# A change to a kernel

A Trainium2 kernel in raw Bass. Each change is traced through the code before it is run; then its result is given, and at the end why.

## The inputs

From the reference program:

~~~python
D_MODEL = 1024
BATCH = 1
SEQ = 256
DEPTH = 2
N_A = DEPTH // 2
N_B = DEPTH - N_A
H_A = 16
NOPE_A = 64
ROPE_A = 32
V_A = 64
Q_LORA = 768
KV_LORA = 256
WIDTH_A = H_A * V_A
QBLOCK = 128
H_B = 16
HD_B = 64
WIDTH_B = H_B * HD_B
MOBA_BLOCK = 256
MOBA_TOPK = 3
QCHUNK = 8
THETA = 10000.0
LN_EPS = 1e-5
RMS_EPS = 1e-6
ALPHA = (2 * DEPTH) ** 0.25
BETA = (8 * DEPTH) ** (-0.25)
DEPTH_2 = 1
EPS = 1e-6
GRID_W = 64
D_MIX = D_MODEL
GLA_HEADS = 4
GLA_DK = 64
GLA_DV = 128
GLA_KEY_WIDTH = GLA_HEADS * GLA_DK
GLA_WIDTH = GLA_HEADS * GLA_DV
GLA_GATE_RANK = 16
GLA_GATE_NORM = 16.0
GLA_CHUNK = 64
ATT_HEADS = 8
ATT_KV_HEADS = 2
ATT_HEAD_DIM = 64
ATT_WIDTH = ATT_HEADS * ATT_HEAD_DIM
ATT_KV_WIDTH = ATT_KV_HEADS * ATT_HEAD_DIM
Q_BLOCK = 128
ROPE_THETA = 10000.0
N_GROUPS = 8
EXPERTS_PER_GROUP = 8
N_EXPERTS = N_GROUPS * EXPERTS_PER_GROUP
TOP_K = 2
D_EXPERT = 512
MOE_BLOCK = 128
D_IN = 2336
_drawn_inputs = setup_inputs
def setup_inputs(seed=0):
    out = dict(first_inputs(seed))
    for name, value in second_inputs(seed + 1).items():
        if name != "x":
            out[name + "_2"] = value
    return out
def setup_inputs(seed=0):
    import zlib
    import numpy as np
    out = dict(_drawn_inputs(seed))
    spreads = {}
    factors = {'mla_q_norm': 8.0,
     'mla_kv_norm': 8.0,
     'gla_up_fwd_bias_2': 3.324,
     'gla_up_bwd_bias_2': 2.951,
     'gla_out_gain_2': 6.815,
     'q_norm_gain_2': 3.028,
     'k_norm_gain_2': 4.171,
     'att_out_gain_2': 3.177,
     'norm2_gain_2': 2.891,
     'b_group_2': 6.954,
     'b_expert_2': 8.0,
     'final_gain_2': 2.834}
    for name, (base, spread) in spreads.items():
        noise = np.random.default_rng([zlib.crc32(name.encode()), seed]).standard_normal(out[name].shape)
        drawn = base * np.exp(spread * noise) if base else spread * noise
        out[name] = __import__('jax').numpy.asarray(drawn.astype(out[name].dtype))
    for name, factor in factors.items():
        out[name] = (out[name] * factor).astype(out[name].dtype)
    return out
~~~

## The kernel

This version passes the check below. Parts that the changes do not touch are left out, as marked.

~~~python
from contextlib import ExitStack
import numpy as np
import concourse.bass as bass
from concourse import mybir
ALU = mybir.AluOpType
ACT = mybir.ActivationFunctionType
AX = mybir.AxisListType
F32 = mybir.dt.float32
F32R = mybir.dt.float32r
BF16 = mybir.dt.bfloat16
I32 = mybir.dt.int32
P = 128
D = 1024
SEQ = 256
TILES = SEQ // P
KD = D // P
H = 16
# ... lines 18 to 20 left out
HD = 64
# ... lines 22 to 28 left out
CHUNK = 64
NCHUNK = SEQ // CHUNK
QH, KVH = 8, 2
# ... lines 32 to 42 left out
SLOT = 4096
LAG = 2
BLOCKS = (
# ... lines 46 to 55 left out
JOBS = []
# ... lines 57 to 66 left out
JOB = {job: n for n, job in enumerate(JOBS)}
def block_of(job):
    name, b, _ = job
    first = min(i for i, x in enumerate(BLOCKS) if x[0] == name)
    return first if name == "mla_w_ukv" else first + b
LAST_JOB = [max(n for n, job in enumerate(JOBS) if block_of(job) == b) for b in range(len(BLOCKS))]
SPLIT = [n for n, block in enumerate(BLOCKS) if block[0] != "w_out_2"]
HI_AREA = dict(zip(SPLIT, ("ring5", "ring1", "heads", "ring5", "ring1",
                           "query", "ring5", "ring1", "rest", "latents",
                           "ring5", "ring1",
                           "heads", "values", "ring5", "ring1",
# ... lines 78 to 84 stand in the diff
for _n, (_name, _w) in enumerate((("mla", 4), ("ln0t0", 1), ("ln0t1", 1), ("ln1t0", 1), ("ln1t1", 1),
# ... lines 86 to 98 left out
        inv = f(10000.0) ** (-np.arange(0, dim, 2, dtype=f) / f(dim))
# ... lines 100 to 104 left out
    inv = f(10000.0) ** (-np.arange(0, 32, 2, dtype=f) / f(32))
# ... lines 106 to 111 left out
    src, dst = i[:, None], i[None, :]
    same = (src // CHUNK) == (dst // CHUNK)
# ... lines 114 to 130 left out
    at, out = 0, {}
# ... lines 132 to 135 left out
def build(nc, t):
    where, const_cols = const_layout()
    with ExitStack() as ctx:
        def sb(name, shape, dt=F32):
            return ctx.enter_context(nc.sbuf_tensor(name, shape, dt))
        def sem(name):
            return ctx.enter_context(nc.semaphore(name))
        bank = [ctx.enter_context(nc.psum_tensor(f"bank{i}", [P, 512], F32)) for i in range(8)]
        proj_bank = bank[0:2]
        tr_bank = bank[2:4]
        score_bank = [bank[4], bank[5], bank[0], bank[1]]
        out_bank = bank[6:8]
# ... lines 148 to 156 left out
        consts = sb("consts", [P, const_cols])
# ... lines 158 to 160 left out
        xt_hi = shared("xt_hi", [P, KD, SEQ], xt_at)
# ... lines 162 to 164 left out
        def within_spare(name, shape, at, dt=F32):
            return nc.alloc_sbuf_tensor_at(name, shape, dt, offset=spare_at + 4 * at)
        gate = within_spare("gate", [P, TILES, D], 0)
# ... lines 168 to 173 stand in the diff
        z_in = within_spare("z_in", [P, TILES, 32], SLOT + 2560)
        ident_b = within_spare("ident_b", [P, P], SLOT + 2624, BF16)
        causal_b = within_spare("causal_b", [P, P], SLOT + 2688, BF16)
        wide_at = aligned()
        wide = sb("wide", [P, TILES, D])
# ... lines 179 to 196 left out
        small = sb("small", [P, 512])
# ... lines 198 to 212 left out
        ident = const("ident")
        q_t, k_t = qk[:, 0:4096], qk[:, 4096:8192]
        q_a = q_t.rearrange("p (h s) -> p h s", h=H)
        k_a = k_t.rearrange("p (h s) -> p h s", h=H)
        q_b = q_t.rearrange("p (h s) -> p h s", h=H)
        k_b = k_t[:, 0:2048].rearrange("p (h s) -> p h s", h=H // 2)
        ln_row = tmp
        q_g = qk[:, 0:1024].rearrange("p (h s) -> p h s", h=QH // 2)
        k_g = qk[:, 1024:1536].rearrange("p (h s) -> p h s", h=KVH)
# ... lines 222 to 286 left out
        proj_in_sbuf = sem("proj_in_sbuf")
        tr_in_psum = sem("tr_in_psum")
        tr_in_sbuf = sem("tr_in_sbuf")
# ... lines 290 to 298 left out
        scores_in_psum = sem("scores_in_psum")
        max_done = sem("max_done")
        probs_done = sem("probs_done")
# ... lines 302 to 307 stand in the diff
        gla_gated = sem("gla_gated")
# ... lines 309 to 371 left out
        out_stored = sem("out_stored")
# ... lines 373 to 380 stand in the diff
        ALL_SUMS = 4 * (ROUNDS * PASSES - 1)
        UNITS_A = UNITS_B = H * TILES
        UNITS_G = QH * TILES
        UNIT0 = {"a": 0, "b": UNITS_A, "g": UNITS_A + UNITS_B}
        OUT0 = {"a": 0, "b": 4, "g": 8}
# ... lines 386 to 404 stand in the diff
            size, area = BLOCKS[b][1] // 2 * BLOCKS[b][3], HI_AREA[b]
# ... lines 406 to 425 left out
        def turned_part(i):
            return tr_bank[i % 2][:].rearrange("p (t c s) -> p t c s", t=TILES, c=2)
        def quarter_signal(i):
# ... lines 429 to 436 stand in the diff
            x_rows = t["x"].rearrange("b (t p) d -> p (b t) d", p=P)
            w_rows = t["mla_w_in"][0][:, 0:512].rearrange("(c p) n -> p c n", p=P)
            for i in range(4):
                if i < 3:
                    part = (slice(0, 256), slice(256, 512), slice(512, D))[i]
                    sp.dma_start(res[:, :, part], x_rows[:, :, part]).then_inc(x_landed[i], 16)
# ... lines 443 to 600 left out
        def _(pool):
            def scale_gla_heads(r, n):
                pool.wait_ge(rsqrt_done, n + 1)
                for tile in range(TILES):
                    o = wide[:, tile, 0:512]
                    o3 = o.rearrange("p (h d) -> p h d", h=4)
                    nc.gpsimd.tensor_tensor(o3, o3, r[:, 4 * tile:4 * tile + 4].rearrange(
                        "p (h a) -> p h a", a=1).to_broadcast([P, 4, GDV]), ALU.mult).then_inc(gla_normed, 1)
# ... lines 609 to 620 stand in the diff
                for odd in range(2):
                    rows = slice(HD * (1 - odd), HD * (2 - odd))
# ... lines 623 to 636 left out
        def _(act):
# ... lines 638 to 669 left out
            def link(ins):
                chain[0] += 1
                ins.then_inc(act_chain, 1)
                act.wait_ge(act_chain, chain[0])
            def split_hi(b, piece, chunks=range(4)):
                k, w, _, hi = piece_of(b, piece)
                if piece == 0 and chunks[0] == 0:
                    act.wait_ge(block_landed[b % FRONT], 16 * (b // FRONT + 1))
                    earlier = [x for x in SPLIT if x < b and HI_AREA[x] == HI_AREA[b]]
                    if earlier:
                        act.wait_ge(proj_in_psum, LAST_JOB[earlier[-1]] + 1)
                if BLOCKS[b][0] != "w_in_2":
                    last = nc.scalar.copy(hi, w)
                else:
                    n = BLOCKS[b][3]
                    for c in chunks:
                        gain = gain_cols[:, GAIN_N1 + 4 * piece + c:GAIN_N1 + 4 * piece + c + 1]
                        last = nc.scalar.mul(hi[:, n * c:n * c + n], w[:, n * c:n * c + n], gain)
                if chunks[-1] == 3:
                    last.then_inc(hi_ready, 1)
            def split_whole(b):
                for piece in range(2):
                    split_hi(b, piece)
# ... lines 693 to 720 left out
                    n = TR["latents"] + 2 * tile + half
# ... lines 722 to 750 left out
            for n, job in enumerate([("mla_w_ukv", b, tile) for b in range(4) for tile in range(TILES)]):
# ... lines 752 to 762 left out
            def head_squares(u):
                v = var[:, RSQRT["gla"][1]:RSQRT["gla"][1] + 4 * TILES]
                if u == 4:
                    act.wait_ge(gla_summed, 2)
                for n in (2 * u - 8, 2 * u - 7) if 4 <= u < 8 else ():
                    nc.scalar.activation(tmp[:, 1, P * n:P * n + P], wide[:, n // 4, P * (n % 4):P * (n % 4) + P],
                                         ACT.Square, accum_out=v[:, n:n + 1]).then_inc(gla_squared, 1)
                tile = {14: 0, UNITS_G: 1}.get(u)
                if tile is not None:
                    column = RSQRT[f"att{tile}"][1]
# ... lines 773 to 793 stand in the diff
                squares(res[:, tile, :], 16 + n + tile, spare).then_inc(sumsq_done, 1)
                act.wait_ge(sumsq_done, n + tile + 1)
            def stream_hi(name, tile):
                for half in range(2):
                    n = TR[name] + 2 * tile + half
# ... lines 799 to 805 stand in the diff
                nc.scalar.mul(stage[:, index, :], start_job(job)[:], scale).then_inc(proj_in_sbuf, 1)
            stream_hi("x1", 0)
            act.wait_ge(tr_in_psum, TR["k_a"] + 8)
            act.wait_ge(proj_in_sbuf, JOB["mla_w_o", 1, 1] + 1)
# ... lines 810 to 816 left out
            for (_, b, tile), src in drained([("moba_w_kv", b, tile) for b in (2, 3) for tile in range(TILES)], 2):
# ... lines 818 to 822 left out
                src = start_job(("moba_w_in", b, tile))
                nc.scalar.mul(stage[:, n, :], src[:], SCALE_B).then_inc(proj_in_sbuf, 1)
            for b, tile in [(b, tile) for b in (2, 3) for tile in range(TILES)]:
                if (b, tile) == (2, 0):
                    split_whole(block_of(("moba_w_in", 3, 0)))
                if (b, tile) == (2, 1):
                    act.wait_ge(tr_in_psum, TR["q_b"] + 4)
                    split_whole(block_of(("moba_w_o", 0, 0)))
                if (b, tile) == (3, 0):
                    split_whole(block_of(("moba_w_o", 1, 0)))
# ... lines 833 to 840 stand in the diff
# ... lines 841 to 849 left out
                src = start_job(("w_in_2", b, tile))
# ... lines 851 to 874 left out
                src = start_job(("w_in_2", 2, tile))
# ... lines 876 to 891 left out
                src = start_job(("w_in_2", 3, tile))
# ... lines 893 to 895 left out
            for tile in range(TILES):
                src = start_job(("w_in_2", 4, tile))
                nc.scalar.activation(gate[:, tile, 0:512], src[:], ACT.Silu, scale=norm1(tile)).then_inc(
                    proj_in_sbuf, 1)
            nc.scalar.activation(small[:, 194:195], const("ones")[:, 0:1], ACT.Exp)
# ... lines 901 to 907 stand in the diff
                act.wait_ge(proj_in_sbuf, JOB["w_out_2", 1, tile] + 1)
# ... lines 909 to 961 left out
        def _(dve):
            chain = [0]
            def link(ins):
                chain[0] += 1
                ins.then_inc(dve_chain, 1)
                dve.wait_ge(dve_chain, chain[0])
# ... lines 968 to 977 left out
            def drain(dst, gain=None, rows=P, width=512):
                n = tr[0]
                dve.wait_ge(tr_in_psum, n + 1)
                src = tr_bank[n % 2][0:rows, 0:width]
                src = src.rearrange("p (c s) -> p c s", s=P)
                if gain is None:
                    ins = nc.vector.tensor_copy(dst, src)
                else:
                    blocks = width // P
                    ins = nc.vector.tensor_tensor(dst, src, gain.rearrange("p (c a) -> p c a", a=1).to_broadcast(
                        [P, blocks, P]), ALU.mult)
                ins.then_inc(tr_in_sbuf, 1)
                tr[0] += 1
            def drain_split(tile, halves=range(2)):
                for half in halves:
                    n = tr[0]
                    dve.wait_ge(tr_in_psum, n + 1)
                    src = tr_bank[n % 2][:].rearrange("p (c s) -> p c s", s=P)
                    at = (slice(None), slice(4 * half, 4 * half + 4), slice(tile * P, tile * P + P))
                    link(nc.vector.tensor_copy(xt_hi[at], src))
                    nc.vector.tensor_tensor(xt_lo[at], src, xt_hi[at].bitcast(F32), ALU.subtract).then_inc(
                        tr_in_sbuf, 1)
                    tr[0] += 1
# ... lines 1001 to 1009 left out
            def split_lo(b, pieces=(0, 1), chunks=range(4)):
                for piece in pieces:
                    k, w, lo, hi = piece_of(b, piece)
                    dve.wait_ge(hi_ready, k + 1)
                    n = BLOCKS[b][3]
                    if BLOCKS[b][0] != "w_in_2":
                        if len(chunks) < 4:
                            at = slice(n * chunks[0], n * (chunks[-1] + 1))
                            w, lo, hi = w[:, at], lo[:, at], hi[:, at]
                        last = nc.vector.tensor_tensor(lo, w, hi.bitcast(F32), ALU.subtract)
                    else:
                        for c in chunks:
                            gain = gain_cols[:, GAIN_N1 + 4 * piece + c:GAIN_N1 + 4 * piece + c + 1]
                            at = slice(n * c, n * c + n)
                            last = nc.vector.scalar_tensor_tensor(lo[:, at], w[:, at], gain, hi[:, at].bitcast(F32),
                                                                  ALU.mult, ALU.subtract)
                    if chunks[-1] == 3:
                        last.then_inc(split_ready, 1)
# ... lines 1028 to 1062 left out
            nc.vector.tensor_copy(causal_b[:], const("causal")).then_inc(masks_cast, 1)
# ... lines 1064 to 1160 left out
            for n in range(8):
                heads_out(k_a, n, 4, P)
                if n < 5:
# ... lines 1164 to 1200 stand in the diff
                ask(rs, nc.vector.tensor_scalar(variances(rs), small[:, column:column + 1], 1 / D, RMS_EPS,
# ... lines 1202 to 1212 left out
            def layer_norm(layer, tile):
# ... lines 1214 to 1216 left out
                nc.vector.memset(small[:, 142:143], 0.0).then_inc(proj_in_sbuf, 1)
                if tile == 0:
                    dve.wait_ge(ln_landed, 32 * (layer + 1))
# ... lines 1220 to 1222 left out
                nc.vector.scalar_tensor_tensor(res[:, tile, :], res[:, tile, :], r, ln_row[:, 1, :], ALU.mult,
# ... lines 1224 to 1231 stand in the diff
                add_half(name, 1, 0).then_inc(proj_in_sbuf, 1)
                split_lo(second, (0,))
# ... lines 1234 to 1298 left out
            nc.vector.tensor_tensor(router_w[:], router_w[:], gain_cols[:, GAIN_N2:GAIN_N2 + KD].rearrange(
                "p (c a) -> p c a", a=1).to_broadcast([P, KD, NG + NE]), ALU.mult).then_inc(router_scaled, 1)
# ... lines 1301 to 1303 left out
            split_lo(block_of(("moba_w_in", 3, 0)), (1,))
# ... lines 1305 to 1316 stand in the diff
            split_lo(block_of(("w_in_2", 2, 0)))
# ... lines 1318 to 1320 left out
            dve.wait_ge(tr_in_psum, TR["z"] + 1)
# ... lines 1322 to 1407 left out
            def gla_variance():
# ... lines 1409 to 1411 left out
            def att_variance(tile):
                v = variances(f"att{tile}")
                dve.wait_ge(att_squared, tile + 1)
                ask(f"att{tile}", nc.vector.tensor_scalar(v, v, 1 / 512, RMS_EPS, ALU.mult, ALU.add))
# ... lines 1416 to 1422 stand in the diff
            drain_xt(GAIN_MIX, [1])
# ... lines 1424 to 1623 left out
        def _(pe):
            tr = [0]
            def transposes(blocks):
                n = tr[0]
                if n >= 2:
                    pe.wait_ge(tr_in_sbuf, n - 1)
                for i, x in enumerate(blocks):
                    rows, cols = x.shape[0], x.shape[-1]
                    last = nc.tensor.transpose(tr_bank[n % 2][0:cols, P * i:P * i + rows], x, ident[0:rows, 0:rows])
                last.then_inc(tr_in_psum, 1)
                tr[0] += 1
            def transpose_rows(src, tile, half):
                transposes([src[:, tile, P * c:P * c + P] for c in range(4 * half, 4 * half + 4)])
# ... lines 1637 to 1674 left out
                n = JOB["mla_w_ukv", part, tile]
# ... lines 1676 to 1686 left out
            def project_whole(job):
                for piece in range(2):
                    project_piece(job, piece)
            def project_split(name, b):
                for piece in range(2):
                    for tile in range(TILES):
# ... lines 1693 to 1739 stand in the diff
                for _ in range(n):
# ... lines 1741 to 1802 left out
            for n in range(8 + LAG):
                if n < 8:
                    project_keys(n // TILES, n % TILES)
                if n < LAG:
# ... lines 1807 to 1813 stand in the diff
                    pe.wait_ge(tr_in_sbuf, TR["k_a"] + h // 2 + 2)
# ... lines 1815 to 1846 stand in the diff
                xt_ready()
# ... lines 1848 to 1854 left out
            def stream_transposed_at(layer, tile):
# ... lines 1856 to 1862 stand in the diff
# ... lines 1863 to 1867 left out
            for b in range(4):
                for piece in range(2):
                    for tile in range(TILES):
                        project_piece(("moba_w_in", b, tile), piece)
# ... lines 1872 to 1882 stand in the diff
# ... lines 1883 to 1908 left out
                pe.wait_ge(proj_in_sbuf, JOB["w_in_2", 2, tile] + 1)
# ... lines 1910 to 1957 left out
            for tile in range(TILES):
# ... lines 1959 to 1977 left out
                pe.wait_ge(proj_in_sbuf, JOB["w_in_2", 4, tile] + 1)
                for h in range(GH):
                    for way in range(2):
                        last = nc.tensor.matmul(proj_bank[tile][:, GDV * h:GDV * h + GDV],
                                                masked[:, way, P * h:P * h + P],
# ... lines 1983 to 2001 stand in the diff
                pe.wait_ge(proj_in_sbuf, JOB["w_out_2", half, tile] + 1)
# ... lines 2003 to 2215 left out
~~~

## The check

Each version is built for the chip and then run in the instruction-level simulator with its race detector on. The run must end, and the outputs must be finite and agree with the reference within bounds. A version can fail by a data race, a semaphore race, a deadlock, NaN or inf, wrong values, a read of memory that it has not written, or a refusal by the build. The simulator fills memory that was never written with NaN and refuses most reads of bytes that still belong to an earlier tile.

## Change 1, to the kernel above

~~~diff
--- before.py
+++ after.py
@@ -78,7 +78,8 @@
                            "heads", "ring5", "ring1", "ring5",
                            "stage", "ring1",
                            "ring5", "values", "ring1", "ring5", "ring1")))
-MIXED_AT = {18: (0, 0), 23: (0, 1), 31: (1, 0)}
+PAIRS = H
+GATE_TURNED_AT = {7: 0, 11: 1, 15: 2}
 KV_ORDER = [(way, step) for step in range(SEQ // 64 - 1) for way in range(2)]
 RSQRT = {}
 _at = 0
@@ -168,6 +169,8 @@
         probs = within_spare("probs", [P, 4, 256], 2048)
         probs_t = within_spare("probs_t", [P, 2, 256], 3072)
         att_kv = within_spare("att_kv", [P, TILES, 256], 3584)
+        pair_probs = within_spare("pair_probs", [P, 2, 512], 2048)
+        pair_probs_t = within_spare("pair_probs_t", [P, 2, 512], 3072)
         latent_row = within_spare("latent_row", [P, D], 3072)
         xt_lo = within_spare("xt_lo", [P, KD, SEQ], SLOT, F32R)
         rope_g = within_spare("rope_g", [P, 4, 128], SLOT + 2048)
@@ -302,6 +305,9 @@
         out_in_psum = sem("out_in_psum")
         out_drained = sem("out_drained")
         mixed_ready = sem("mixed_ready")
+        inverse_ready = sem("inverse_ready")
+        mixed_hi = sem("mixed_hi")
+        mixed_split = sem("mixed_split")
         gla_squared = sem("gla_squared")
         att_squared = sem("att_squared")
         gla_normed = sem("gla_normed")
@@ -373,8 +379,8 @@
         block = ctx.enter_context(nc.Block())
         TR = {}
         count = 0
-        for name, n in (("x", 4), ("gains", 1), ("latents", 4), ("q_a", 8), ("k_a", 8), ("att_a", 32), ("o_a", 4),
-                        ("x1", 4), ("k_b", 4), ("q_b", 4), ("att_b", 32), ("o_b", 4), ("u", 4),
+        for name, n in (("x", 4), ("gains", 1), ("latents", 4), ("q_a", 8), ("k_a", 8), ("att_a", 16), ("o_a", 4),
+                        ("x1", 4), ("k_b", 4), ("q_b", 4), ("att_b", 16), ("o_b", 4), ("u", 4),
                         ("z", 2), ("gla", 2), ("gqa_q", 2), ("gqa_k", 2), ("att_g", 16), ("mixed", 4), ("routed", 4)):
             TR[name] = count
             count += n
@@ -386,19 +392,30 @@
         def state_of(way, step):
             n = 3 * way + step
             return state[:, n] if n < 4 else state_b[:, n - 4]
-        def unit_of(kind, u):
-            per_tile = QH if kind == "g" else H
-            return u % per_tile, u // per_tile
-        def score_bank_of(kind, u):
-            if kind == "g" or u < H:
-                return score_bank[u % 4]
-            return (score_bank[0], score_bank[1], score_bank[3])[(u - H) % 3]
-        def score_bank_before(kind, u):
-            same = [x for x in range(u) if score_bank_of(kind, x) is score_bank_of(kind, u)]
+        def heads_of(p):
+            return 2 * (p % (PAIRS // 2)), p // (PAIRS // 2)
+        def pair_bank(p):
+            if p < PAIRS // 2:
+                return score_bank[p % 4]
+            return (score_bank[0], score_bank[1], score_bank[3])[(p - PAIRS // 2) % 3]
+        def pair_before(p):
+            same = [x for x in range(p) if pair_bank(x) is pair_bank(p)]
             return same[-1] if same else None
-        def tr_of_unit(kind, u):
-            ahead = 0 if kind == "g" else sum(u > at - 3 for at in MIXED_AT)
-            return TR["att_" + kind] + u + ahead
+        def tr_of_pair(kind, p):
+            return TR["att_" + kind] + p + sum(p > at - 2 for at in GATE_TURNED_AT)
+        def inverse_of(kind, k):
+            a = 416 + 8 * (OUT0[kind] + k)
+            return small[:, a:a + 8]
+        def gate_half(kind, k):
+            tile, half = k // 2, k % 2
+            g = gate[:, tile, 512 * half:512 * half + 512].rearrange("p (h d) -> p h d", h=8)
+            return g, inverse_of(kind, k).rearrange("p (h a) -> p h a", a=1).to_broadcast([P, 8, HD])
+        def mixed_half(k):
+            tile, half = k // 2, k % 2
+            return wide[:, tile, 512 * half:512 * half + 512].rearrange("p (c s) -> p c s", s=P)
+        def mixed_at(k):
+            tile, half = k // 2, k % 2
+            return slice(None), slice(4 * half, 4 * half + 4), slice(tile * P, tile * P + P)
         def slot_of(b):
             return FRONT_SLOT[b % FRONT]
         def hi_of(b, piece):
@@ -429,8 +446,8 @@
             return quarter_landed[i] if i < 3 else block_landed[0]
         def split_ahead(b, n):
             return SPLIT[SPLIT.index(b) + n]
-        def keys_of(kind, tile):
-            return SEQ if kind == "g" else P * (tile + 1)
+        def keys_of(tile):
+            return P * (tile + 1)
         @block.sync
         def _(sp):
             sp.dma_start(consts[:, 0:P], t["consts"][:, 0:P]).then_inc(ident_landed, 16)
@@ -609,12 +626,10 @@
                     pool.wait_ge(gla_normed, tile + 1)
                     nc.gpsimd.tensor_tensor(o, o, gate[:, tile, 0:512], ALU.mult).then_inc(gla_gated, 1)
             def gate_outputs(kind):
-                for n in range(4):
-                    tile, group = n // TILES, n % TILES
-                    half = slice(512 * group, 512 * group + 512)
-                    pool.wait_ge(out_drained, OUT0[kind] + n + 1)
-                    nc.gpsimd.tensor_tensor(wide[:, tile, half], wide[:, tile, half], gate[:, tile, half],
-                                            ALU.mult).then_inc(mixed_ready, 1)
+                for n in range(3):
+                    pool.wait_ge(inverse_ready, OUT0[kind] + n + 1)
+                    g, inv = gate_half(kind, n)
+                    nc.gpsimd.tensor_tensor(g, g, inv, ALU.mult).then_inc(mixed_ready, 1)
             def zero_other_heads():
                 pool.wait_ge(proj_in_psum, JOB["moba_w_in", 0, 1] + 1)
                 pairs = q_b.rearrange("p (c two) s -> p c two s", two=2)
@@ -773,21 +788,37 @@
                     act.wait_ge(out_drained, OUT0["g"] + tile + 1)
                     nc.scalar.activation(tmp[:, 0, 512 * tile:512 * tile + 512], wide[:, tile, 512:1024],
                                          ACT.Square, accum_out=var[:, column:column + 1]).then_inc(att_squared, 1)
-            def softmax_units(kind, units):
-                for u in range(units):
-                    if kind == "g":
-                        head_squares(u)
-                    if kind == "b" and 24 <= u < 28:
-                        split_hi(block_of(("w_in_2", 0, 0)), (u - 24) // 2, range(2 * (u % 2), 2 * (u % 2) + 2))
-                    n = UNIT0[kind] + u
-                    keys = keys_of(kind, unit_of(kind, u)[1])
+            def mixed_to_hi(kind, k):
+                act.wait_ge(out_drained, OUT0[kind] + k + 1)
+                nc.scalar.copy(xt_hi[mixed_at(k)], mixed_half(k)).then_inc(mixed_hi, 1)
+            def softmax_pairs(kind):
+                for p in range(PAIRS):
+                    if kind == "b" and 12 <= p < 14:
+                        for chunks in (range(2), range(2, 4)):
+                            split_hi(block_of(("w_in_2", 0, 0)), p - 12, chunks)
+                    keys = keys_of(heads_of(p)[1])
+                    act.wait_ge(max_done, UNIT0[kind] + 2 * p + 2)
+                    if p >= 2:
+                        act.wait_ge(tr_in_psum, tr_of_pair(kind, p - 2) + 1)
+                    for j in range(2):
+                        n, at = UNIT0[kind] + 2 * p + j, slice(keys * j, keys * j + keys)
+                        nc.scalar.activation(pair_probs[:, p % 2, at], pair_bank(p)[:, at], ACT.Exp,
+                                             bias=neg_max[:, n:n + 1], accum_out=row_sum[:, n:n + 1]).then_inc(
+                            probs_done, 1)
+                    if p in (8, 12):
+                        mixed_to_hi(kind, p // 4 - 2)
+                mixed_to_hi(kind, 2)
+            def softmax_units():
+                for u in range(UNITS_G):
+                    head_squares(u)
+                    n = UNIT0["g"] + u
                     act.wait_ge(max_done, n + 1)
                     if u >= 4:
-                        act.wait_ge(tr_in_psum, tr_of_unit(kind, u - 4) + 1)
-                    nc.scalar.activation(probs[:, u % 4, 0:keys], score_bank_of(kind, u)[:, 0:keys], ACT.Exp,
+                        act.wait_ge(tr_in_psum, TR["att_g"] + u - 4 + 1)
+                    nc.scalar.activation(probs[:, u % 4, :], score_bank[u % 4][:, 0:SEQ], ACT.Exp,
                                          bias=neg_max[:, n:n + 1], accum_out=row_sum[:, n:n + 1]).then_inc(
                         probs_done, 1)
-            softmax_units("a", UNITS_A)
+            softmax_pairs("a")
             load_ln(0)
             def stream_squares(n, tile, spare=tmp[:, 0, :]):
                 act.wait_ge(res_ready, n + tile + 1)
@@ -799,7 +830,9 @@
                     act.wait_ge(tr_in_psum, n + 1)
                     nc.scalar.copy(xt_hi[:, 4 * half:4 * half + 4, tile * P:tile * P + P],
                                    tr_bank[n % 2][:].rearrange("p (c s) -> p c s", s=P)).then_inc(x_hi_drained, 1)
-            split_whole(block_of(("moba_w_kv", 0, 0)))
+            split_hi(block_of(("moba_w_kv", 0, 0)), 0)
+            mixed_to_hi("a", 3)
+            split_hi(block_of(("moba_w_kv", 0, 0)), 1)
             act.wait_ge(out_in_psum, OUT0["a"] + 4)
             split_whole(block_of(("moba_w_kv", 1, 0)))
             def take_heads(job, index, scale=1.0):
@@ -833,8 +866,9 @@
                 src = start_job(("moba_w_in", b, tile))
                 nc.scalar.activation(gate[:, tile, 512 * (b - 2):512 * (b - 1)], src[:], ACT.Silu).then_inc(
                     proj_in_sbuf, 1)
-            softmax_units("b", UNITS_B)
+            softmax_pairs("b")
             load_ln(1)
+            mixed_to_hi("b", 3)
             act.wait_ge(out_in_psum, OUT0["b"] + 4)
             split_whole(block_of(("w_in_2", 1, 0)))
             act.wait_ge(up_zeroed, 1)
@@ -901,7 +935,7 @@
             for tile in range(TILES):
                 act.wait_ge(gla_intra, tile + 1)
                 nc.scalar.copy(wide[:, tile, 0:512], proj_bank[tile][:]).then_inc(gla_copied, 1)
-            softmax_units("g", UNITS_G)
+            softmax_units()
             head_squares(UNITS_G)
             act.wait_ge(gla_gated, 2)
             for tile in range(TILES):
@@ -1164,37 +1198,76 @@
                     half_of_output(n + 1)
             row_sum = small[:, 256:256 + 80]
             neg_max = small[:, 336:336 + 80]
-            inverse = small[:, 416:416 + 80]
-            def attention(kind, units, depth, beside=()):
+            def invert(kind, k):
+                n = UNIT0[kind] + 8 * k
+                dve.wait_ge(probs_done, n + 8)
+                return nc.vector.reciprocal(inverse_of(kind, k), row_sum[:, n:n + 8])
+            def gate_turned(k):
+                drain(mixed_half(k))
+            def gate_multiplied(kind, k):
+                dve.wait_ge(tr_in_sbuf, tr[0])
+                dve.wait_ge(out_in_psum, OUT0[kind] + k + 1)
+                src = out_bank[k % 2][:].rearrange("p (c s) -> p c s", s=P)
+                nc.vector.tensor_tensor(mixed_half(k), src, mixed_half(k), ALU.mult).then_inc(out_drained, 1)
+            def mixed_to_lo(kind, k):
+                dve.wait_ge(mixed_hi, OUT0[kind] + k + 1)
+                nc.vector.tensor_tensor(xt_lo[mixed_at(k)], mixed_half(k), xt_hi[mixed_at(k)].bitcast(F32),
+                                        ALU.subtract).then_inc(mixed_split, 1)
+            def pair_max(kind, p):
+                n, keys = UNIT0[kind] + 2 * p, keys_of(heads_of(p)[1])
+                dve.wait_ge(scores_in_psum, n + 2)
+                nc.vector.tensor_reduce(neg_max[:, n:n + 2],
+                                        pair_bank(p)[:, 0:2 * keys].rearrange("p (h k) -> p h k", h=2),
+                                        AX.X, ALU.max, negate=True).then_inc(max_done, 2)
+            def pair_turned(p):
+                width = 2 * keys_of(heads_of(p)[1])
+                drain(pair_probs_t[:, p % 2, 0:width].rearrange("p (c s) -> p c s", s=P), width=width)
+            def attention_pairs(kind, beside=()):
+                for step in range(PAIRS + 2):
+                    if step < PAIRS:
+                        pair_max(kind, step)
+                    if step == PAIRS + 1:
+                        link(invert(kind, 3))
+                        g, inv = gate_half(kind, 3)
+                        nc.vector.tensor_tensor(g, g, inv, ALU.mult).then_inc(mixed_ready, 1)
+                    if step >= 2:
+                        pair_turned(step - 2)
+                    if step in GATE_TURNED_AT:
+                        gate_turned(GATE_TURNED_AT[step])
+                    if step - 1 in GATE_TURNED_AT:
+                        gate_multiplied(kind, GATE_TURNED_AT[step - 1])
+                    if step - 2 in GATE_TURNED_AT:
+                        mixed_to_lo(kind, GATE_TURNED_AT[step - 2])
+                    if step in (5, 9, 13):
+                        invert(kind, step // 4 - 1).then_inc(inverse_ready, 1)
+                    if step in beside:
+                        beside[step]()
+            def attention(units, depth, beside):
                 for u in range(units + depth + 1):
                     if u < units:
-                        n = UNIT0[kind] + u
+                        n = UNIT0["g"] + u
                         dve.wait_ge(scores_in_psum, n + 1)
-                        nc.vector.tensor_reduce(neg_max[:, n:n + 1],
-                                                score_bank_of(kind, u)[:, 0:keys_of(kind, unit_of(kind, u)[1])],
+                        nc.vector.tensor_reduce(neg_max[:, n:n + 1], score_bank[u % 4][:, 0:SEQ],
                                                 AX.X, ALU.max, negate=True).then_inc(max_done, 1)
                     m = u - depth
                     if 0 <= m < units:
-                        keys = keys_of(kind, unit_of(kind, m)[1])
-                        drain(probs_t[:, m % 2, 0:keys].rearrange("p (c s) -> p c s", s=P), width=keys)
+                        drain(probs_t[:, m % 2, :].rearrange("p (c s) -> p c s", s=P), width=SEQ)
                     if u in beside:
                         beside[u]()
                     m = u - depth - 1
                     if m >= 0 and m % 8 == 7:
                         k = m // 8
-                        sums = row_sum[:, UNIT0[kind] + m - 7:UNIT0[kind] + m + 1]
-                        inv = inverse[:, 8 * (k % 2):8 * (k % 2) + 8]
-                        dve.wait_ge(probs_done, UNIT0[kind] + m + 1)
+                        sums = row_sum[:, UNIT0["g"] + m - 7:UNIT0["g"] + m + 1]
+                        inv = inverse_of("g", k)
+                        dve.wait_ge(probs_done, UNIT0["g"] + m + 1)
                         link(nc.vector.reciprocal(inv, sums))
-                        dve.wait_ge(out_in_psum, OUT0[kind] + k + 1)
-                        tile, group = (k, 1) if kind == "g" else (k // 2, k % 2)
+                        dve.wait_ge(out_in_psum, OUT0["g"] + k + 1)
                         nc.vector.tensor_tensor(
-                            wide[:, tile, 512 * group:512 * group + 512].rearrange("p (h d) -> p h d", h=8),
+                            wide[:, k, 512:1024].rearrange("p (h d) -> p h d", h=8),
                             out_bank[k % 2][:].rearrange("p (h d) -> p h d", h=8),
                             inv.rearrange("p (h a) -> p h a", a=1).to_broadcast([P, 8, HD]), ALU.mult).then_inc(
                                 out_drained, 1)
-            attention("a", UNITS_A, 3, {
-                18: lambda: drain_split(0, [0]), 23: lambda: drain_split(0, [1]), 31: lambda: drain_split(1, [0])})
+            attention_pairs("a")
             def ask_norm1(tile):
                 rs, column = f"norm1t{tile}", 18 + tile
                 dve.wait_ge(sumsq_done, 2 + tile + 1)
@@ -1224,8 +1297,11 @@
                                                ALU.add).then_inc(res_ready, 1)
                 dve.wait_ge(res_ready, 2 * layer + tile + 1)
             def output_side(layer, name, first, second):
+                kind = "ab"[layer]
+                gate_turned(3)
+                gate_multiplied(kind, 3)
                 add_half(name, 0, 0).then_inc(proj_in_sbuf, 1)
-                drain_split(1, [1])
+                mixed_to_lo(kind, 3)
                 first()
                 link(add_half(name, 0, 1))
                 layer_norm(layer, 0)
@@ -1305,12 +1381,10 @@
             split_lo(block_of(("moba_w_o", 0, 0)))
             split_lo(block_of(("moba_w_o", 1, 0)), (0,))
             first_att = block_of(("w_in_2", 0, 0))
-            attention("b", UNITS_B, 3, {
-                18: lambda: drain_split(0, [0]), 23: lambda: drain_split(0, [1]), 31: lambda: drain_split(1, [0]),
-                20: lambda: split_lo(block_of(("moba_w_o", 1, 0)), (1,), range(0, 2)),
-                21: lambda: split_lo(block_of(("moba_w_o", 1, 0)), (1,), range(2, 4)),
-                27: lambda: split_lo(first_att, (0,), range(0, 2)), 28: lambda: split_lo(first_att, (0,), range(2, 4)),
-                29: lambda: split_lo(first_att, (1,), range(0, 2)), 30: lambda: split_lo(first_att, (1,), range(2, 4))})
+            attention_pairs("b", {
+                10: lambda: split_lo(block_of(("moba_w_o", 1, 0)), (1,), range(0, 2)),
+                11: lambda: split_lo(block_of(("moba_w_o", 1, 0)), (1,), range(2, 4)),
+                14: lambda: split_lo(first_att, (0,)), 15: lambda: split_lo(first_att, (1,))})
             nc.vector.memset(up_w, 0.0).then_inc(up_zeroed, 1)
             output_side(1, "moba_w_o", lambda: None, block_of(("w_in_2", 1, 0)))
             ask_norm1(1)
@@ -1416,7 +1490,7 @@
             def att_scaled(tile):
                 nc.vector.tensor_scalar(wide[:, tile, 512:1024], wide[:, tile, 512:1024], rsqrt(f"att{tile}"), None,
                                         ALU.mult).then_inc(mixed_ready, 1)
-            attention("g", UNITS_G, 3, {9: gla_variance, 15: lambda: att_variance(0), 17: lambda: att_scaled(0),
+            attention(UNITS_G, 3, {9: gla_variance, 15: lambda: att_variance(0), 17: lambda: att_scaled(0),
                                         18: lambda: drain_xt(GAIN_MIX, [0])})
             att_variance(1)
             att_scaled(1)
@@ -1693,47 +1767,81 @@
                         project_piece((name, b, tile), piece)
             def xt_ready():
                 pe.wait_ge(tr_in_sbuf, tr[0])
-            def attention(kind, units, depth, scores, values, beside):
+            def attention_pairs(kind, scores, values, last_job, beside):
+                def score(p):
+                    h, tile = heads_of(p)
+                    keys, dst = keys_of(tile), pair_bank(p)
+                    before = pair_before(p)
+                    if before is not None:
+                        pe.wait_ge(probs_done, UNIT0[kind] + 2 * before + 2)
+                    if p == 2:
+                        pe.wait_ge(proj_in_sbuf, JOB[last_job] + 1)
+                    for j in range(2):
+                        lhs, rhs = scores(h + j, tile, keys)
+                        nc.tensor.matmul(dst[:, keys * j:keys * j + keys], lhs, rhs, start=(j == 0), stop=False,
+                                         skip_group_check=True)
+                    nc.tensor.matmul(dst[:, 0:2 * keys].rearrange("p (h k) -> p h k", h=2)[:, :, keys - P:keys],
+                                     ident_b[:], causal_b.rearrange("p (a k) -> p a k", a=1).to_broadcast([P, 2, P]),
+                                     start=False, stop=True, skip_group_check=True).then_inc(scores_in_psum, 2)
+                for step in range(PAIRS + 3):
+                    if step < PAIRS:
+                        score(step)
+                    p = step - 2
+                    if 0 <= p < PAIRS:
+                        pe.wait_ge(probs_done, UNIT0[kind] + 2 * p + 2)
+                        transposes([pair_probs[:, p % 2, P * k:P * k + P]
+                                    for k in range(2 * keys_of(heads_of(p)[1]) // P)])
+                    if step in GATE_TURNED_AT:
+                        gate_transposed(kind, GATE_TURNED_AT[step])
+                    for task in beside.get(step, ()):
+                        task()
+                    p = step - 3
+                    if p >= 0:
+                        h, tile = heads_of(p)
+                        keys = keys_of(tile)
+                        pe.wait_ge(tr_in_sbuf, tr_of_pair(kind, p) + 1)
+                        if p % 4 == 0 and p >= 8:
+                            pe.wait_ge(out_drained, OUT0[kind] + p // 4 - 1)
+                        for k in range(keys // P):
+                            for j in range(2):
+                                at = slice(keys * j + P * k, keys * j + P * k + P)
+                                last = nc.tensor.matmul(
+                                    out_bank[p // 4 % 2][HD * j:HD * j + HD, P * (p % 4):P * (p % 4) + P],
+                                    values(h + j, k), pair_probs_t[:, p % 2, at], start=(k == 0),
+                                    stop=(k == keys // P - 1))
+                        if p % 4 == 3:
+                            last.then_inc(out_in_psum, 1)
+            def gate_transposed(kind, k):
+                pe.wait_ge(mixed_ready, OUT0[kind] + k + 1)
+                transpose_rows(gate, k // 2, k % 2)
+            def attention(units, depth, scores, values, beside):
                 def score(u):
-                    h, tile = unit_of(kind, u)
-                    keys = keys_of(kind, tile)
-                    dst = score_bank_of(kind, u)
+                    dst = score_bank[u % 4]
                     if u >= 4:
-                        pe.wait_ge(probs_done, UNIT0[kind] + score_bank_before(kind, u) + 1)
-                    lhs, rhs = scores(h, tile, keys)
-                    causal = kind != "g"
-                    last = nc.tensor.matmul(dst[:, 0:keys], lhs, rhs, start=True, stop=not causal)
-                    if causal:
-                        last = nc.tensor.matmul(dst[:, keys - P:keys], ident_b[:], causal_b[:],
-                                                start=False, stop=True)
-                    last.then_inc(scores_in_psum, 1)
-                paired = kind == "g"
+                        pe.wait_ge(probs_done, UNIT0["g"] + u - 3)
+                    lhs, rhs = scores(u % QH, u // QH)
+                    nc.tensor.matmul(dst[:, 0:SEQ], lhs, rhs, start=True, stop=True).then_inc(scores_in_psum, 1)
                 for u in range(units + depth + 1):
-                    if u < units and not (paired and u % 2):
+                    if u < units and u % 2 == 0:
                         score(u)
-                        if paired:
-                            score(u + 1)
-                            if u == 2:
-                                pe.wait_ge(tr_in_sbuf, tr[0] - 1)
-                                nc.tensor.matmul(tr_bank[tr[0] % 2][:], ident, consts[:, 0:512], start=True, stop=True)
+                        score(u + 1)
+                        if u == 2:
+                            pe.wait_ge(tr_in_sbuf, tr[0] - 1)
+                            nc.tensor.matmul(tr_bank[tr[0] % 2][:], ident, consts[:, 0:512], start=True, stop=True)
                     m = u - depth
                     if 0 <= m < units:
-                        pe.wait_ge(probs_done, UNIT0[kind] + m + 1)
-                        transposes([probs[:, m % 4, P * k:P * k + P]
-                                    for k in range(keys_of(kind, unit_of(kind, m)[1]) // P)])
+                        pe.wait_ge(probs_done, UNIT0["g"] + m + 1)
+                        transposes([probs[:, m % 4, P * k:P * k + P] for k in range(TILES)])
                     if u in beside:
                         beside[u]()
                     m = u - depth - 1
                     if m >= 0:
-                        h, tile = unit_of(kind, m)
-                        pe.wait_ge(tr_in_sbuf, tr_of_unit(kind, m) + 1)
-                        if m % 8 == 0 and m >= 16:
-                            pe.wait_ge(out_drained, OUT0[kind] + m // 8 - 1)
-                        blocks = keys_of(kind, tile) // P
-                        for k in range(blocks):
+                        h = m % QH
+                        pe.wait_ge(tr_in_sbuf, TR["att_g"] + m + 1)
+                        for k in range(TILES):
                             last = nc.tensor.matmul(out_bank[m // 8 % 2][:, HD * (h % 8):HD * (h % 8) + HD],
                                                     probs_t[:, m % 2, P * k:P * k + P], values(h, k),
-                                                    start=(k == 0), stop=(k == blocks - 1))
+                                                    start=(k == 0), stop=(k == TILES - 1))
                         if m % 8 == 7:
                             last.then_inc(out_in_psum, 1)
             def keep_busy(n):
@@ -1807,7 +1915,6 @@
                     query_heads(8 - LAG + n)
                 else:
                     key_heads(n - LAG)
-            pe.wait_ge(proj_in_sbuf, JOB["mla_w_ukv", 3, 1] + 1)
             pe.wait_ge(masks_cast, 1)
             def scores_a(h, tile, keys):
                 if tile == 0 and h % 4 == 0:
@@ -1815,32 +1922,27 @@
                 return q_a[:, h, tile * P:tile * P + P], k_a[:, h, 0:keys]
             def values_ab(h, k):
                 return val[:, k, HD * h:HD * h + HD]
-            def mixed_transposed(kind, tile, half):
-                pe.wait_ge(mixed_ready, OUT0[kind] + 2 * tile + half + 1)
-                transpose_rows(wide, tile, half)
+            def mixed_to_come(kind, k):
+                return lambda: pe.wait_ge(mixed_split, OUT0[kind] + k + 1)
+            def bank_read(kind, p):
+                return lambda: pe.wait_ge(probs_done, UNIT0[kind] + 2 * p + 2)
             def first_output(kind, name):
-                def begin(b, last_unit):
-                    pe.wait_ge(probs_done, UNIT0[kind] + last_unit + 1)
-                    project_piece((name, b, 0), 0, (0,))
-                def first_half():
-                    pe.wait_ge(tr_in_sbuf, tr_of_unit(kind, 15) + 2)
-                    begin(0, 14)
-                def second_half():
-                    pe.wait_ge(tr_in_sbuf, tr_of_unit(kind, 20) + 2)
-                    project_piece((name, 0, 0), 1, (0,))
                 def part(b, piece, chunk):
                     return lambda: project_piece((name, b, 0), piece, (chunk,))
-                return {18: lambda: mixed_transposed(kind, 0, 0), 20: first_half, 21: part(0, 0, 1), 22: part(0, 0, 2),
-                        23: lambda: mixed_transposed(kind, 0, 1), 24: part(0, 0, 3), 25: second_half,
-                        27: part(0, 1, 1), 28: part(0, 1, 2), 30: part(0, 1, 3),
-                        31: lambda: mixed_transposed(kind, 1, 0), 32: lambda: begin(1, 30),
-                        33: part(1, 0, 1), 34: part(1, 0, 2), 35: part(1, 0, 3)}
+                return {10: (mixed_to_come(kind, 0), bank_read(kind, 6), part(0, 0, 0)),
+                        11: (part(0, 0, 1),), 12: (part(0, 0, 2),), 13: (part(0, 0, 3),),
+                        14: (mixed_to_come(kind, 1), part(0, 1, 0), part(0, 1, 1)),
+                        15: (part(0, 1, 2), part(0, 1, 3)),
+                        16: (bank_read(kind, 13), part(1, 0, 0), part(1, 0, 1)),
+                        17: (part(1, 0, 2),), 18: (part(1, 0, 3),)}
             def rest_of_output(kind, name, following, layer):
                 project_piece((name, 1, 0), 1, (0, 1))
-                mixed_transposed(kind, 1, 1)
+                gate_transposed(kind, 3)
                 project_piece((name, 1, 0), 1, (2, 3))
-                xt_ready()
-                project_whole((name, 0, 1))
+                mixed_to_come(kind, 2)()
+                project_piece((name, 0, 1), 0)
+                mixed_to_come(kind, 3)()
+                project_piece((name, 0, 1), 1)
                 project_piece((name, 1, 1), 0)
                 stream_transposed_at(layer, 0)
                 project_piece((name, 1, 1), 1)
@@ -1856,7 +1958,7 @@
                 pe.wait_ge(res_ready, 2 * layer + tile + 1)
                 for half in range(2):
                     transpose_rows(res, tile, half)
-            attention("a", UNITS_A, 3, scores_a, values_ab, first_output("a", "mla_w_o"))
+            attention_pairs("a", scores_a, values_ab, ("mla_w_ukv", 3, 1), first_output("a", "mla_w_o"))
             rest_of_output("a", "mla_w_o", "moba_w_kv", 0)
             def heads_back(n, roped):
                 pe.wait_ge(heads_roped, roped)
@@ -1872,11 +1974,10 @@
                     for n in (2 * b - 2, 2 * b - 1) if b in (1, 2) and piece == 0 else ():
                         heads_back(n, 13 + n)
             xt_ready()
-            pe.wait_ge(proj_in_sbuf, JOB["moba_w_in", 3, 1] + 1)
             def scores_b(h, tile, keys):
                 return q_b[:, h, tile * P:tile * P + P], k_b[:, h // 2, 0:keys]
             pe.wait_ge(q_b_zeroed, 2)
-            attention("b", UNITS_B, 3, scores_b, values_ab, first_output("b", "moba_w_o"))
+            attention_pairs("b", scores_b, values_ab, ("moba_w_in", 3, 1), first_output("b", "moba_w_o"))
             rest_of_output("b", "moba_w_o", "w_in_2", 1)
             for tile in range(TILES):
                 pe.wait_ge(proj_in_sbuf, JOB["w_in_2", 0, tile] + 1)
@@ -1983,19 +2084,19 @@
                                                 val[:, tile, GDV * h:GDV * h + GDV],
                                                 start=(way == 0), stop=(way == 1))
                 last.then_inc(gla_intra, 1)
-            def scores_g(h, tile, keys):
+            def scores_g(h, tile):
                 if tile == 0 and h == 2:
                     pe.wait_ge(gla_copied, 2)
                 if tile == 0 and h == 4:
                     pe.wait_ge(gla_summed, 2)
                 at = slice(HD * (h % 2), HD * (h % 2) + HD)
-                return q_g[at, h // 2, tile * P:tile * P + P], k_g[at, h // (QH // KVH), 0:keys]
+                return q_g[at, h // 2, tile * P:tile * P + P], k_g[at, h // (QH // KVH), :]
             def mixed_g_transposed(tile):
                 pe.wait_ge(mixed_ready, 8 + tile + 1)
                 pe.wait_ge(gla_gated, tile + 1)
                 for half in range(2):
                     transpose_rows(wide, tile, half)
-            attention("g", UNITS_G, 3, scores_g,
+            attention(UNITS_G, 3, scores_g,
                       lambda h, k: att_kv[:, k, 128 + HD * (h // (QH // KVH)):128 + HD * (h // (QH // KVH)) + HD],
                       {18: lambda: mixed_g_transposed(0)})
             def stream_transposed(tile, half):
~~~

### Trace

**Step 1. The diff in order.**
- Constants: `MIXED_AT` goes; `PAIRS = 16` and `GATE_TURNED_AT = {7: 0, 11: 1, 15: 2}` come.
- SBUF: `pair_probs` at 2048 and `pair_probs_t` at 3072, each [P,2,512], in the spare area.
- Semaphores: `inverse_ready`, `mixed_hi`, `mixed_split` are new.
- `TR`: `att_a` and `att_b` go from 32 to 16.
- Helpers: `heads_of`, `pair_bank`, `pair_before`, `tr_of_pair`, `inverse_of`, `gate_half`, `mixed_half`, `mixed_at`; `keys_of` loses an argument.
- Pool: `gate_outputs` runs three trips, scales `gate` in place, and waits on `inverse_ready`.
- ACT: `mixed_to_hi`, `softmax_pairs`, and a g-only `softmax_units`; new placements around the splits.
- DVE: `attention_pairs`, a g-only `attention`, and a new start of `output_side`.
- PE: `attention_pairs`, `gate_transposed`, a g-only `attention`, `first_output`, `rest_of_output`; the waits on the last job move to p == 2.

**Step 2. Spare-area bytes.** `gate` takes words 0 to 2048, `pair_probs` 2048 to 3072, `pair_probs_t` 3072 to 4096, and `xt_lo` starts at `SLOT` = 4096. The new pair fits exactly. `att_kv` at 3584 overlaps `pair_probs_t`; its visible reader is the third attention. The lines that write it are left out.

**Step 3. Score banks.** Pairs 0 to 7 use banks 4, 5, 0, 1 in turn. Pairs 8 to 15 use 4, 5, 1, 4, 5, 1, 4, 5. `pair_before(8)` is 4, `pair_before(10)` is 7 and `pair_before(15)` is 12; each is waited on through `probs_done`. Bank 0 is last used by pair 6 and bank 1 by pair 13. `bank_read(kind, 6)` and `bank_read(kind, 13)` match these before the two projections.

**Step 4. Does the second head's `start=False` matmul keep its scores?** With j = 0, `start=True` clears the bits of the whole bank over the written quadrants, as the Trainium skill's PSUM page states. Head 1 writes disjoint columns with clear bits and overwrites. The mask matmul then finds the bits set and adds to both heads. For tile 0, keys = 128, it covers columns 0:128 and 128:256; for tile 1 it covers 128:256 and 384:512. These sums are right.

**Step 5. Output matmuls.** Head j goes to partitions 64j to 64j+63, so the two open groups lie in different quadrants, and the k loop accumulates separately. Column block p % 4 of `out_bank[p // 4 % 2]` then holds heads 2c and 2c+1 transposed. `gate_transposed` gives the same layout, and `gate_multiplied` takes one PSUM input and one SBUF input. The bank is refilled at p = 8 only after `out_drained` reaches `OUT0` + 1.

**Step 6. Transpose counter.** At step 7 PE transposes pair 5, then gate 0; DVE runs `pair_turned(5)`, then `gate_turned(0)`. `tr_of_pair` adds one when p > 5, so pair 6 is counted after gate 0. Sixteen pairs and four gate transposes make 20, which equals `att_a` plus `o_a`. The index agrees.

**Step 7. Reuse of `pair_probs` and `pair_probs_t`.** ACT waits for the transpose of pair p − 2 before rewriting its slot. DVE rewrites `pair_probs_t[p % 2]` after the transpose of pair p, which PE issues after the output matmuls of pair p − 2. The Trainium skill says PE matmuls complete in program order, so the rewrite is ordered.

**Step 8. `mixed_hi`, `mixed_split`, `out_drained`, layer a.** ACT calls `mixed_to_hi` for k = 0 after pair 8, for 1 after pair 12, for 2 at the end, and for 3 in the following code. DVE calls `mixed_to_lo` at steps 9, 13, 17 and in `output_side`. That is four increments of each per layer, against targets of `OUT0[kind] + k + 1`. `OUT0["b"]` is 4, so these counts hold in layer b too.

**Step 9. `mixed_ready`.** Pool supplies three increments, and DVE supplies the fourth at step 17 through `nc.vector.tensor_tensor(g, g, inv, ALU.mult).then_inc(mixed_ready, 1)`. Could DVE's come early and stand for one of Pool's? DVE has passed `gate_turned(2)` by then, which needs a PE transpose that waited for the third Pool increment. The total is four per layer, in order.

**Step 10. `inverse_ready`: does it also reach four per layer?** The wait is `pool.wait_ge(inverse_ready, OUT0[kind] + n + 1)` for n in 0, 1, 2. The only increment is in `if step in (5, 9, 13): invert(kind, step // 4 - 1).then_inc(inverse_ready, 1)`, which gives k = 0, 1, 2. The fourth inversion is `link(invert(kind, 3))`, and `link` increments `dve_chain`, not `inverse_ready`.

Layer a: targets 1, 2, 3 are met at steps 5, 9, 13, and the semaphore ends at 3.

Layer b: `OUT0["b"]` = 4, so the targets are 5, 6, 7. DVE's step 5 raises the semaphore from 3 to 4, and Pool's n = 0 is still waiting for 5. The semaphore is declared by this diff, so an unchanged line left out cannot increment it.

**Step 11. Does step 9's increment arrive and merely delay Pool?** PE in layer b at step 7 runs `gate_transposed("b", 0)`, which waits for `mixed_ready` ≥ 5. Layer a left it at 4, and Pool's n = 0 multiply is the next increment. PE stops there.

DVE at step 7 runs `pair_max` for pair 7, `pair_turned(5)`, then `gate_turned(0)`, whose `drain` waits on `tr_in_psum` for the gate transpose that PE has not issued. DVE stops before step 9, the next place that would raise `inverse_ready` to 5.

Pool waits on DVE, DVE on PE and PE on Pool. The cycle is closed on every schedule. Even without it, target 7 is out of reach, since layer b ends at 6.

**Step 12. Remaining places before that point.** `inverse_of` reaches column 496 of 512, inside the old `inverse` span. The `max_done` and `scores_in_psum` increments of 2 are paired with waits of `n + 2` on DVE and `UNIT0[kind] + 2 * p + 2` on ACT. The Trainium skill's overview says compute semaphores go by 1, which leaves a small doubt about a refusal. At p == 2 the moved wait precedes the first score in bank 0 and the first use of `val` at step 3.

**Step 13. Weighing.** Layer a traces cleanly through the printed lines. The fault that is certain is the base of `inverse_ready` in layer b: three increments per layer against a base of four. The forecast is a hang in the second attention at step 7, with Pool at `inverse_ready` ≥ 5, PE at `mixed_ready` ≥ 5 and DVE at the gate transpose. A refusal of increments by 2 is a distant second.

Verdict before the run: it deadlocks (chance of passing: 2 in 100).

### Result

The version deadlocked.

~~~text
DeadlockException: Deadlock detected!
simulate(): machine quiescent with 18 timeline(s) still parked — deadlock:
  core 0 I-152: parked on SemWait { wait: SyncWait { sync_type: semaphore, id: 125, ant_name: Some("proj_in_psum"), wait_mode: sem_ge_imm, wait_value: Some(49), wait_reg: None }, receive_overhead_ns: 0 }
  core 0 I-1738: parked on SemWait { wait: SyncWait { sync_type: semaphore, id: 127, ant_name: Some("tr_in_psum"), wait_mode: sem_ge_imm, wait_value: Some(64), wait_reg: None }, receive_overhead_ns: 7 }
  core 0 I-4270: parked on SemWait { wait: SyncWait { sync_type: semaphore, id: 143, ant_name: Some("mixed_ready"), wait_mode: sem_ge_imm, wait_value: Some(5), wait_reg: None }, receive_overhead_ns: 12 }
  core 0 I-458: parked on SemWait { wait: SyncWait { sync_type: semaphore, id: 144, ant_name: Some("inverse_ready"), wait_mode: sem_ge_imm, wait_value: Some(5), wait_reg: None }, receive_overhead_ns: 35 }
[cut]
~~~

## Trying a fix

Step 10 found this: the message, cut after four waits, parks `inverse_ready` at 5 and `mixed_ready` at 5, with `tr_in_psum` at 64 matching step 11's likely gate wait. Pool needs a base of three per layer; changing its target leaves the correct DVE increments alone.

~~~diff
--- before.py
+++ after.py
@@ -628,5 +628,5 @@
             def gate_outputs(kind):
                 for n in range(3):
-                    pool.wait_ge(inverse_ready, OUT0[kind] + n + 1)
+                    pool.wait_ge(inverse_ready, 3 * (OUT0[kind] // 4) + n + 1)
                     g, inv = gate_half(kind, n)
                     nc.gpsimd.tensor_tensor(g, g, inv, ALU.mult).then_inc(mixed_ready, 1)
~~~

Layer a keeps targets 1, 2, 3 and layer b gets 4, 5, 6, exactly DVE's increments at steps 5, 9 and 13. `mixed_ready` still rises by four per layer. No storage moves. The remaining risk is a fault hidden behind the hang: DVE now reaches the `up_w` memset without waiting for the last output matmul, and the placement of `up_w` is left out. The printed counts otherwise agree, so passing is more likely. Chance of passing: 72 in 100.

The patched version passed the check.

The run confirms that targets 4, 5 and 6 let layer b finish and pass the check; the patched version was not run on a chip. The patch cures the fault: the wait now counts increments that exist. It gives up no overlap and no part of the change. The risk raised over the `up_w` memset rested on left-out lines, and the check reported nothing there. A fourth `inverse_ready` increment per layer on DVE would be another place to mend.

## Why change 1 failed

The rule, from the code and the message, is that a wait above any reachable count never ends. Before the change, `gate_outputs` waited on `out_drained`, which is raised four times per layer, so the base `OUT0` fitted there. The new semaphore took over that base with one signal fewer. A chip would hang too, since the closed cycle is in the program itself (not run).

The trace in hindsight. Step 10 decided it by counting three increments against a base of four, and step 11 closed the cycle. Both hold against the message and the passing run.

Step 12's doubt about `max_done` and `scores_in_psum` rising by 2 is settled for the build and simulator: the program was built, and the patched version keeps those lines and passes. It was no second fault. Step 2 left the writer of `att_kv` to left-out lines; the patched version keeps that overlap, so the check does not object to it.

To carry over. When a wait is moved to a new semaphore that is shared by repeated layers, count that semaphore's increments per layer and compare them with the base offset the wait reuses; an offset table made for another semaphore may count a step the new one never signals.
